# Input LayerNorm gain/bias loading and Vector-engine tidying in a fused attention, retention and PEER layer

A Trainium2 kernel in raw Bass, reviewed for correctness before it was run.

## The reference

~~~python
import math
import jax, jax.numpy as jnp
from jax import lax
import numpy as np
D_MODEL = 2048
BATCH = 1
SEQ = 256
DEPTH = 1
N_META = 16
BLOCK = 128
PAD = BLOCK - N_META
ATT_WIDTH = D_MODEL // 2
ATT_HEAD_DIM = 64
ATT_Q_HEADS = ATT_WIDTH // ATT_HEAD_DIM
ATT_KV_HEADS = 2
ATT_GROUP = ATT_Q_HEADS // ATT_KV_HEADS
ATT_KV_WIDTH = ATT_KV_HEADS * ATT_HEAD_DIM
WINDOW = 128
ROPE_THETA = 10000.0
RET_WIDTH = D_MODEL - ATT_WIDTH
RET_HEAD_DIM = 256
RET_HEADS = RET_WIDTH // RET_HEAD_DIM
MIX_WIDTH = ATT_WIDTH + RET_WIDTH
SPLITS = [ATT_WIDTH,
          ATT_WIDTH + ATT_KV_WIDTH,
          ATT_WIDTH + 2 * ATT_KV_WIDTH,
          ATT_WIDTH + 2 * ATT_KV_WIDTH + RET_WIDTH,
          ATT_WIDTH + 2 * ATT_KV_WIDTH + 2 * RET_WIDTH,
          ATT_WIDTH + 2 * ATT_KV_WIDTH + 3 * RET_WIDTH]
IN_COLS = ATT_WIDTH + 2 * ATT_KV_WIDTH + 4 * RET_WIDTH
PEER_HEADS = 8
PEER_N_KEYS = 128
PEER_N_EXPERTS = PEER_N_KEYS * PEER_N_KEYS
PEER_D_KEY = 256
PEER_HALF = PEER_D_KEY // 2
PEER_TOPK = 16
PEER_TOKEN_BLOCK = 128
DEEPNORM_ALPHA = (2 * DEPTH) ** 0.25
DEEPNORM_BETA = (8 * DEPTH) ** -0.25
LN_EPS = 1e-5
GN_EPS = 1e-5
NEG = -1e30
kernel_name = "hymba_swa_sink_retnet_peer_deepnorm"
def layer_norm(x, g, b):
    xf = x.astype(jnp.float32)
    mu = jnp.mean(xf, axis=-1, keepdims=True)
    var = jnp.mean(jnp.square(xf - mu), axis=-1, keepdims=True)
    y = (xf - mu) * lax.rsqrt(var + LN_EPS) * g.astype(jnp.float32) + b.astype(jnp.float32)
    return y.astype(x.dtype)
def rope(t, pos):
    dh = t.shape[-1]
    inv = ROPE_THETA ** (-jnp.arange(0, dh, 2, dtype=jnp.float32) / dh)
    ang = pos.astype(jnp.float32)[:, None] * inv[None, :]
    cos = jnp.cos(ang)[None, :, None, :]
    sin = jnp.sin(ang)[None, :, None, :]
    tf = t.astype(jnp.float32)
    t1, t2 = tf[..., : dh // 2], tf[..., dh // 2:]
    return jnp.concatenate([t1 * cos - t2 * sin, t2 * cos + t1 * sin], axis=-1).astype(t.dtype)
def sliding_window_attention(q, k, v, sinks):
    B, Lp = q.shape[0], q.shape[1]
    nb = Lp // BLOCK
    qb = q.reshape(B, nb, BLOCK, ATT_KV_HEADS, ATT_GROUP, ATT_HEAD_DIM).astype(jnp.float32)
    def with_prev(t):
        tb = t.reshape(B, nb, BLOCK, ATT_KV_HEADS, ATT_HEAD_DIM).astype(jnp.float32)
        prev = jnp.concatenate([jnp.zeros_like(tb[:, :1]), tb[:, :-1]], axis=1)
        return jnp.concatenate([prev, tb], axis=2)
    kb, vb = with_prev(k), with_prev(v)
    scores = jnp.einsum('bnqhgd,bnkhd->bnhgqk', qb, kb) * (ATT_HEAD_DIM ** -0.5)
    blk = jnp.arange(nb)[:, None] * BLOCK
    qpos = blk + jnp.arange(BLOCK)[None, :]
    kpos = blk - BLOCK + jnp.arange(2 * BLOCK)[None, :]
    diff = qpos[:, :, None] - kpos[:, None, :]
    mask = (diff >= 0) & (diff < WINDOW) & (kpos[:, None, :] >= PAD)
    scores = jnp.where(mask[None, :, None, None], scores, NEG)
    sink = sinks.astype(jnp.float32).reshape(1, 1, ATT_KV_HEADS, ATT_GROUP, 1, 1)
    m = jnp.maximum(jnp.max(scores, axis=-1, keepdims=True), sink)
    p = jnp.exp(scores - m)
    denom = jnp.sum(p, axis=-1, keepdims=True) + jnp.exp(sink - m)
    p = p / denom
    out = jnp.einsum('bnhgqk,bnkhd->bnqhgd', p, vb)
    return out.reshape(B, Lp, ATT_Q_HEADS * ATT_HEAD_DIM).astype(q.dtype)
def chunkwise_retention(q, k, v):
    B, Lp = q.shape[0], q.shape[1]
    nb = Lp // BLOCK
    log_gamma = jnp.log(1.0 - 2.0 ** (-5.0 - jnp.arange(RET_HEADS, dtype=jnp.float32)))
    idx = jnp.arange(BLOCK, dtype=jnp.float32)
    rel = idx[:, None] - idx[None, :]
    inner_decay = jnp.where(rel[None] >= 0,
                            jnp.exp(jnp.maximum(rel, 0.0)[None] * log_gamma[:, None, None]), 0.0)
    q_decay = jnp.exp((idx[None, :] + 1.0) * log_gamma[:, None])[:, :, None]
    k_decay = jnp.exp((BLOCK - 1.0 - idx[None, :]) * log_gamma[:, None])[:, :, None]
    chunk_decay = jnp.exp(BLOCK * log_gamma)[:, None, None]
    def to_chunks(t):
        return t.astype(jnp.float32).reshape(B, nb, BLOCK, RET_HEADS, t.shape[-1]).transpose(1, 0, 3, 2, 4)
    qs, ks, vs = to_chunks(q), to_chunks(k * (RET_HEAD_DIM ** -0.5)), to_chunks(v)
    def step(state, inp):
        qc, kc, vc = inp
        att = jnp.einsum('bhid,bhjd->bhij', qc, kc) * inner_decay
        o = jnp.einsum('bhij,bhje->bhie', att, vc) + jnp.einsum('bhid,bhde->bhie', qc * q_decay, state)
        state = state * chunk_decay + jnp.einsum('bhjd,bhje->bhde', kc * k_decay, vc)
        return state, o
    state0 = jnp.zeros((B, RET_HEADS, RET_HEAD_DIM, v.shape[-1]), jnp.float32)
    _, o = lax.scan(step, state0, (qs, ks, vs))
    return o.transpose(1, 0, 3, 2, 4).reshape(B, Lp, RET_HEADS, v.shape[-1])
def hybrid_mixer(h, w_in, sinks, w_out, pos, key_valid):
    B, Lp, _ = h.shape
    proj = h @ w_in
    aq, ak, av, rq, rk, rv, rg = jnp.split(proj, SPLITS, axis=-1)
    aq = rope(aq.reshape(B, Lp, ATT_Q_HEADS, ATT_HEAD_DIM), pos)
    ak = rope(ak.reshape(B, Lp, ATT_KV_HEADS, ATT_HEAD_DIM), pos)
    av = av.reshape(B, Lp, ATT_KV_HEADS, ATT_HEAD_DIM)
    att_out = sliding_window_attention(aq, ak, av, sinks)
    rq = rope(rq.reshape(B, Lp, RET_HEADS, RET_HEAD_DIM), pos)
    rk = rope((rk * key_valid).reshape(B, Lp, RET_HEADS, RET_HEAD_DIM), pos)
    rv = rv.reshape(B, Lp, RET_HEADS, RET_HEAD_DIM)
    ret = chunkwise_retention(rq, rk, rv)
    mu = jnp.mean(ret, axis=-1, keepdims=True)
    var = jnp.mean(jnp.square(ret - mu), axis=-1, keepdims=True)
    ret = ((ret - mu) * lax.rsqrt(var + GN_EPS)).reshape(B, Lp, RET_WIDTH)
    ret_out = (jax.nn.silu(rg.astype(jnp.float32)) * ret).astype(h.dtype)
    mixed = jnp.concatenate([att_out, ret_out], axis=-1)
    return mixed @ w_out
def peer(h, wq, subkeys, u_tab, v_tab):
    B, Lp, D = h.shape
    T = B * Lp
    t = h.reshape(T, D)
    q = (t @ wq).reshape(T, PEER_HEADS, 2, PEER_HALF).astype(jnp.float32)
    s = jnp.einsum('thpc,hpnc->thpn', q, subkeys.astype(jnp.float32))
    sv, si = lax.top_k(s, PEER_TOPK)
    cand = (sv[:, :, 0, :, None] + sv[:, :, 1, None, :]).reshape(T, PEER_HEADS, PEER_TOPK * PEER_TOPK)
    fv, fi = lax.top_k(cand, PEER_TOPK)
    i1 = jnp.take_along_axis(si[:, :, 0], fi // PEER_TOPK, axis=-1)
    i2 = jnp.take_along_axis(si[:, :, 1], fi % PEER_TOPK, axis=-1)
    ids = (i1 * PEER_N_KEYS + i2).reshape(T, PEER_HEADS * PEER_TOPK)
    gates = jax.nn.softmax(fv, axis=-1).reshape(T, PEER_HEADS * PEER_TOPK)
    nblk = T // PEER_TOKEN_BLOCK
    def expert_block(args):
        tb, idb, gb = args
        u = jnp.take(u_tab, idb, axis=0)
        a = jax.nn.gelu(jnp.einsum('td,ted->te', tb, u).astype(jnp.float32), approximate=False)
        vv = jnp.take(v_tab, idb, axis=0)
        return jnp.einsum('te,ted->td', (gb * a).astype(vv.dtype), vv)
    out = lax.map(expert_block, (t.reshape(nblk, PEER_TOKEN_BLOCK, D),
                                 ids.reshape(nblk, PEER_TOKEN_BLOCK, -1),
                                 gates.reshape(nblk, PEER_TOKEN_BLOCK, -1)))
    return out.reshape(B, Lp, D).astype(h.dtype)
def setup_inputs(seed: int = 0) -> dict:
    key = jax.random.key(seed)
    ks = jax.random.split(key, 16)
    nrm = lambda k, shape: jax.random.normal(k, shape, jnp.float32)
    x = nrm(ks[0], (BATCH, SEQ, D_MODEL))
    meta_tokens = nrm(ks[1], (N_META, D_MODEL))
    ln_in_g = 1.0 + 0.02 * nrm(ks[2], (D_MODEL,))
    ln_in_b = 0.02 * nrm(ks[3], (D_MODEL,))
    beta = DEEPNORM_BETA
    col_scale = jnp.concatenate([
        jnp.ones((ATT_WIDTH + ATT_KV_WIDTH,), jnp.float32),
        jnp.full((ATT_KV_WIDTH,), beta, jnp.float32),
        jnp.ones((2 * RET_WIDTH,), jnp.float32),
        jnp.full((RET_WIDTH,), beta, jnp.float32),
        jnp.ones((RET_WIDTH,), jnp.float32)])
    w_in = nrm(ks[4], (DEPTH, D_MODEL, IN_COLS)) * (D_MODEL ** -0.5) * col_scale
    att_sinks = 0.5 * nrm(ks[5], (DEPTH, ATT_Q_HEADS))
    w_out = nrm(ks[6], (DEPTH, MIX_WIDTH, D_MODEL)) * (MIX_WIDTH ** -0.5) * beta
    ln_mix_g = 1.0 + 0.02 * nrm(ks[7], (DEPTH, D_MODEL))
    ln_mix_b = 0.02 * nrm(ks[8], (DEPTH, D_MODEL))
    peer_wq = nrm(ks[9], (DEPTH, D_MODEL, PEER_HEADS * PEER_D_KEY)) * (D_MODEL ** -0.5)
    peer_subkeys = nrm(ks[10], (DEPTH, PEER_HEADS, 2, PEER_N_KEYS, PEER_HALF)) * (PEER_HALF ** -0.5)
    peer_u = nrm(ks[11], (DEPTH, PEER_N_EXPERTS, D_MODEL)) * (D_MODEL ** -0.5)
    peer_v = nrm(ks[12], (DEPTH, PEER_N_EXPERTS, D_MODEL)) * beta
    ln_ffn_g = 1.0 + 0.02 * nrm(ks[13], (DEPTH, D_MODEL))
    ln_ffn_b = 0.02 * nrm(ks[14], (DEPTH, D_MODEL))
    return {"x": x, "meta_tokens": meta_tokens, "ln_in_g": ln_in_g, "ln_in_b": ln_in_b,
            "w_in": w_in, "att_sinks": att_sinks, "w_out": w_out,
            "ln_mix_g": ln_mix_g, "ln_mix_b": ln_mix_b,
            "peer_wq": peer_wq, "peer_subkeys": peer_subkeys, "peer_u": peer_u, "peer_v": peer_v,
            "ln_ffn_g": ln_ffn_g, "ln_ffn_b": ln_ffn_b}
def reference(x, meta_tokens, ln_in_g, ln_in_b, w_in, att_sinks, w_out, ln_mix_g, ln_mix_b,
              peer_wq, peer_subkeys, peer_u, peer_v, ln_ffn_g, ln_ffn_b):
    B = x.shape[0]
    pad = jnp.zeros((B, PAD, D_MODEL), x.dtype)
    meta = jnp.broadcast_to(meta_tokens.astype(x.dtype)[None], (B, N_META, D_MODEL))
    h = jnp.concatenate([pad, meta, x], axis=1)
    Lp = h.shape[1]
    slot = jnp.arange(Lp, dtype=jnp.int32)
    pos = slot - PAD
    key_valid = (slot >= PAD)[None, :, None].astype(x.dtype)
    h = layer_norm(h, ln_in_g, ln_in_b)
    for l in range(DEPTH):
        mix = hybrid_mixer(h, w_in[l], att_sinks[l], w_out[l], pos, key_valid)
        h = layer_norm(DEEPNORM_ALPHA * h + mix, ln_mix_g[l], ln_mix_b[l])
        ffn = peer(h, peer_wq[l], peer_subkeys[l], peer_u[l], peer_v[l])
        h = layer_norm(DEEPNORM_ALPHA * h + ffn, ln_ffn_g[l], ln_ffn_b[l])
    return h[:, BLOCK:]
_drawn_inputs = setup_inputs
def setup_inputs(seed=0):
    import zlib
    import numpy as np
    out = dict(_drawn_inputs(seed))
    spreads = {}
    factors = {'att_sinks': 8.0, 'ln_ffn_g': 2.779, 'ln_ffn_b': 2.788}
    for name, (base, spread) in spreads.items():
        noise = np.random.default_rng([zlib.crc32(name.encode()), seed]).standard_normal(out[name].shape)
        drawn = base * np.exp(spread * noise) if base else spread * noise
        out[name] = __import__('jax').numpy.asarray(drawn.astype(out[name].dtype))
    for name, factor in factors.items():
        out[name] = (out[name] * factor).astype(out[name].dtype)
    return out
~~~

## The kernel before

This version passed the check below.

Parts that the change does not touch are left out, as marked.

~~~python
import math
from contextlib import ExitStack
import concourse.bass as bass
from concourse import mybir
F32 = mybir.dt.float32
F32R = mybir.dt.float32r
U32 = mybir.dt.uint32
ALU = mybir.AluOpType
ACT = mybir.ActivationFunctionType
AX = mybir.AxisListType
P = 128
D = 2048
KC = D // P
META = 16
TILES = 2
TOK = TILES * P
KEYS = META + TOK
GCOLS = 512
QK = 2
LOADS = KC // QK
LATE = 3 * LOADS // 4
NRAW, NSPLIT = 4, 6
STAGES = 3
AQ_HEADS, AHD = 16, 64
RET_HEADS, RHD = 4, 256
COL_AK = AQ_HEADS * AHD
COL_RET = COL_AK + 4 * AHD
LN_EPS = 1e-5
ALPHA = 2.0 ** 0.25
NEG = -1e30
NORM_TILES = (TILES, 1, TILES, TILES)
PH, TOPK, NKEY = 8, 16, 128
PICKS = PH * TOPK
PARTS = PH
SLOTS = (8, 4)
OCT = 8
TURNS = TOPK // OCT
GROUP = 4
PAIR = GROUP // 2
BANKS = 4
GRID_BANKS = 2
ROUNDS = P // (BANKS * GROUP)
FILLS = BANKS * 2
POOL_FILLS = (3, 7)
HOT_SLOTS = 3
V_RAW, V_SPLIT = 4, 2
C_ROPE_A = 0
C_ROPE_R = C_ROPE_A + 3 * 64
C_MASK = C_ROPE_R + 3 * 256
C_DECAY = C_MASK + 144 + 256
C_END = C_DECAY + RET_HEADS * 2 * TOK
# ... lines 52 to 59 left out
GROUPS = projection_groups()
# ... lines 61 to 85 left out
SCHED = schedule()
# ... lines 87 to 140 left out
PLAN = Plan()
def build(nc, x, meta, ln_in_g, ln_in_b, w_in, sinks, w_out, ln_mix_g, ln_mix_b, wq, subkeys,
          peer_u, peer_v, ln_ffn_g, ln_ffn_b, consts, ident_c, iota_c, out):
    with ExitStack() as ctx:
        sem = lambda name: ctx.enter_context(nc.semaphore(name))
        def at(name, shape, offset, dt=F32):
            return nc.alloc_sbuf_tensor_at(name, [P] + shape, dt, offset=offset)
        small = lambda name, shape, dt=F32: ctx.enter_context(nc.sbuf_tensor(name, [P] + shape, dt))
# ... lines 149 to 161 left out
        KB = 1024
# ... lines 163 to 205 left out
        U = [at(f"U{i}", [D], r) for i, r in enumerate((r_tail, r_tail + 8 * KB, r_hT, r_hT + 8 * KB)
# ... lines 207 to 221 left out
        h_saved = nc.dram_tensor("h_saved", (TOK, D), F32, kind="Internal").ap()
        def psum(name, dt=F32):
            return ctx.enter_context(nc.psum_tensor(name, [P, 512], dt))
        pj = [psum(f"pj{i}") for i in range(4)]
        tb = [psum(f"tb{i}") for i in range(2)]
        db = [psum(f"db{i}") for i in range(2)]
        consts_in = sem("consts_in")
        x_in = [sem(f"x_in{i}") for i in range(3)]
        gb_in = sem("gb_in")
        raw_in = [sem(f"raw_in{i}") for i in range(NRAW)]
        hi_done = sem("hi_done")
        lo_done = {"pool": sem("lo_done_pool"), "dve": sem("lo_done_dve")}
        w_used = sem("w_used")
        saved, back = sem("saved"), sem("back")
        tables_in = sem("tables_in")
        pj_full = sem("pj_full")
        pj_read = {"dve": sem("pj_read_dve"), "act": sem("pj_read_act")}
        t_full, t_hi = sem("t_full"), sem("t_hi")
        t_read = {"dve": sem("t_read_dve"), "act": sem("t_read_act")}
        d_full, d_read = sem("d_full"), sem("d_read")
        stage_full = sem("stage_full")
        dve_step = sem("dve_step")
        act_step = sem("act_step")
        norm_var, norm_sd = sem("norm_var"), sem("norm_sd")
        ln_part, ln_done = sem("ln_part"), sem("ln_done")
        soft_max, soft_exp, soft_prob = sem("soft_max"), sem("soft_exp"), sem("soft_prob")
        ret_gated = sem("ret_gated")
        gate_ready, keys_taken = sem("gate_ready"), sem("keys_taken")
        gvar, gsd = sem("gvar"), sem("gsd")
        picks_ready = sem("picks_ready")
        fexp_in, fexp_out = sem("fexp_in"), sem("fexp_out")
        def rope_tab(kind, b, n):
            half = AHD // 2 if kind[0] == "a" else RHD // 2
            o = (C_ROPE_A if kind[0] == "a" else C_ROPE_R) + b * 2 * half
            return consts_sb[0:n, o:o + half], consts_sb[0:n, o + half:o + 2 * half]
        mask = [consts_sb[:, C_MASK:C_MASK + 144], consts_sb[:, C_MASK + 144:C_MASK + 400]]
        decay = consts_sb[:, C_DECAY:C_END].rearrange("p (h m q) -> p h m q", h=RET_HEADS, m=2)
        rows = lambda b: META if b == 2 else P
        spots = {0: (0, P), 1: (P, TOK), 2: (TOK, KEYS)}
        keyspots = {2: (0, META), 0: (META, META + P), 1: (META + P, KEYS)}
        lo = [0, META]
        nkeys = [META + P, TOK]
        loads = [(w_in, c0, n, q) for _, c0, n, _ in GROUPS for q in range(LOADS)]
        loads += [(src, g * GCOLS, GCOLS, q) for src in (w_out, wq) for g in range(4) for q in range(LOADS)]
        first_out = len(GROUPS) * LOADS
        first_wq = first_out + 4 * LOADS
        last_unit = [PLAN.unit[("proj", g, GROUPS[g][3][-1])] for g in range(len(GROUPS))]
        last_unit += [PLAN.unit[(kind, g, b)] for kind, b in (("out", 1), ("pq", 3)) for g in range(4)]
        def wait_used(eng, n):
# ... lines 271 to 279 left out
        def split_rest(eng, n):
            cols = loads[n][2]
            eng.tensor_tensor(w_lo[:, n % NSPLIT, :, 0:cols], w_raw[:, n % NRAW, :, 0:cols],
                              w_hi[:, n % NSPLIT, :, 0:cols].bitcast(F32), ALU.subtract).then_inc(lo_done[lo_by(n)], 1)
        def wait_t_read(eng, t):
            last, count = PLAN.t_read[t]
# ... lines 286 to 295 left out
        alpha_ready, seeded = sem("alpha_ready"), sem("seeded")
        v_in = [sem(f"v_in{i}") for i in range(V_RAW)]
        g_rounded = sem("g_rounded")
        v_added = sem("v_added")
        v_rounded, v_split, v_used = sem("v_rounded"), sem("v_split"), sem("v_used")
        out_done = sem("out_done")
        acc = [tb + db, pj]
        by_key = lambda n: qT[:, n, :].rearrange("p (m k) -> p m k", m=16)
        sv, si, sif = by_key(0), by_key(1).bitcast(U32), by_key(2)
        fv = qT[:, 3, 0:PICKS].rearrange("p (m k) -> p m k", m=8)
        fi = qT[:, 3, PICKS:].bitcast(U32).rearrange("p (m k) -> p m k", m=8)
        by_half = lambda n: qT[:, n, :].rearrange("p (s m k) -> p s m k", s=2, m=8)
        fab, fabf = by_half(4).bitcast(U32), by_half(5)
        block = ctx.enter_context(nc.Block())
        @block.sync
        def _(sp):
            sp.dma_start(h[:, 0, :], x[0:P, :]).then_inc(x_in[0], 16)
            sp.dma_start(h[:, 1, :], x[P:TOK, :]).then_inc(x_in[1], 16)
            sp.dma_start(gb[:, 0, :], ln_in_g.partition_broadcast(P)).then_inc(gb_in, 16)
            sp.dma_start(gb[:, 1, :], ln_in_b.partition_broadcast(P)).then_inc(gb_in, 16)
            sp.dma_start(ident[:, :], ident_c).then_inc(consts_in, 16)
            sp.dma_start(xm, meta).then_inc(x_in[2], 16)
            sp.dma_start(iota[:, :], iota_c).then_inc(consts_in, 16)
            sp.dma_start(sink[:, :], sinks.partition_broadcast(P)).then_inc(consts_in, 16)
            for n, (src, c0, cols, q) in enumerate(loads):
                if n >= NRAW:
                    wait_split(sp, n - NRAW)
                sp.dma_start(w_raw[:, n % NRAW, :, 0:cols],
                             src[q * QK * P:(q + 1) * QK * P, c0:c0 + cols]
                             .rearrange("(k p) c -> p k c", p=P)).then_inc(raw_in[n % NRAW], 16)
                if n == NRAW + NSPLIT - 1:
                    sp.wait_ge(ln_part, 4 * TILES)
                    sp.wait_ge(ln_done, 1)
                    sp.dma_start(consts_sb[:, :], consts).then_inc(tables_in, 16)
                    for tile in range(TILES):
                        sp.dma_start(h_saved[tile * P:(tile + 1) * P, :], h[:, tile, :]).then_inc(saved, 16)
                if n == first_out + LATE + NSPLIT - 1:
                    sp.wait_ge(d_full, PLAN.d[("retO", 3)][0] + 1)
                    sp.wait_ge(ret_gated, 4)
                    sp.wait_ge(saved, 32)
                    for tile in range(TILES):
                        sp.dma_start(h[:, tile, :], h_saved[tile * P:(tile + 1) * P, :]).then_inc(back, 16)
                    sp.dma_start(gb[:, 0, :], ln_mix_g.partition_broadcast(P)).then_inc(gb_in, 16)
                    sp.dma_start(gb[:, 1, :], ln_mix_b.partition_broadcast(P)).then_inc(gb_in, 16)
                if n > first_wq and (n % LOADS == 0 or n == len(loads) - 1):
                    sub = (n - first_wq) // LOADS - (n % LOADS == 0)
                    if sub:
# ... lines 343 to 348 left out
            for k in range(V_RAW):
# ... lines 350 to 353 left out
                if k == 3:
                    sp.wait_ge(hot_used, 2 + TILES * ROUNDS * FILLS)
                load_chunk(k, k)
            for first, end in ((1, 16), (16, NKEY // V_RAW)):
# ... lines 358 to 361 left out
                if first == 1:
                    sp.wait_ge(v_split, 16)
                    sp.dma_start(gb_last[:, 0, :], ln_ffn_g.partition_broadcast(P)).then_inc(gb_in, 16)
                    sp.dma_start(gb_last[:, 1, :], ln_ffn_b.partition_broadcast(P)).then_inc(gb_in, 16)
            for tile in range(TILES):
                for half in range(2):
                    cols = slice(half * D // 2, (half + 1) * D // 2)
                    sp.wait_ge(ln_part, 4 * (2 * TILES + tile) + 2 * half + 2)
                    sp.dma_start(out[tile * P:(tile + 1) * P, cols], result[:, tile, cols]).then_inc(out_done, 16)
            sp.wait_ge(out_done, 32 * TILES)
        @block.tensor
        def _(pe):
# ... lines 374 to 382 left out
            def d_bank(d):
                if d >= 2:
                    pe.wait_ge(d_read, d - 1)
                return db[d % 2]
            def product(units, group, q0, q1, lhs, rows_of, cols, ready=None):
                for q in range(q0, q1):
                    n = group * LOADS + q
# ... lines 390 to 406 left out
            for job in SCHED:
# ... lines 408 to 448 left out
                elif kind == "attS":
                    _, g, tile = job
                    if (g, tile) == (0, 0):
                        wait_t_read(pe, PLAN.t[("rope", 2, 2)][0])
                    for i, d in enumerate(PLAN.d[job]):
                        bank = d_bank(d)
# ... lines 455 to 492 left out
                elif kind == "retS":
                    hd = job[1]
                    c = 2 * (hd % 2)
                    d0, d1 = PLAN.d[job]
                    wait_t_read(pe, PLAN.t[("rope", 4 if hd < 2 else 8, 2)][0])
                    bank = d_bank(d0)
                    for k in range(2):
# ... lines 500 to 578 left out
            for e in ("act", "dve"):
                pe.wait_ge(t_read[e], max(n for last, n in PLAN.t_read if last == e))
            pe.wait_ge(d_read, sum(map(len, PLAN.d.values())))
            pe.wait_ge(pj_read["act"], PLAN.freed[-1]["act"])
            def seed(tile, c):
                return nc.tensor.matmul(acc[tile][c][:, :], alphaI[:, :], h[:, tile, c * 512:(c + 1) * 512],
                                        start=True, stop=False, skip_group_check=True)
            for tile in range(TILES):
# ... lines 587 to 600 left out
                with pe.Fori(0, ROUNDS) as i:
                    r = i + tile * ROUNDS
                    for b in range(BANKS):
                        pe.wait_ge(grid_read, r * BANKS + b + 1)
                        bank = pj[b % GRID_BANKS]
                        for f in range(2):
                            g = 2 * b + f
                            if tile == 0:
                                pe.wait_ge(hot_full[0], i * FILLS + g + 1)
                                src = hot[0][f]
                            elif g in POOL_FILLS:
                                m = POOL_FILLS.index(g)
                                pe.wait_ge(hot_full[0], i * len(POOL_FILLS) + (ROUNDS * FILLS + m + 1))
                                src = hot[0][m]
                            else:
                                m = sum(x not in POOL_FILLS for x in range(g))
                                pe.wait_ge(hot_full[1], i * (FILLS - len(POOL_FILLS)) + m + 1)
                                src = hot[1][m % HOT_SLOTS]
                            for j in range(PAIR):
# ... lines 620 to 641 left out
        def _(act):
# ... lines 643 to 655 left out
            def round_weights(until):
                for n in range(rounded[0], min(until, len(loads))):
# ... lines 658 to 660 left out
                    cols = loads[n][2]
                    nc.scalar.copy(w_hi[:, n % NSPLIT, :, 0:cols], w_raw[:, n % NRAW, :, 0:cols]).then_inc(hi_done, 1)
                    rounded[0] = n + 1
            for job in SCHED:
# ... lines 665 to 689 left out
                elif kind == "rope":
# ... lines 691 to 702 left out
                    dst = {"aq": lambda: qT[:, 4 * g:4 * g + 4, b * P:(b + 1) * P],
                           "akv": lambda: kT[:, :, k0:k1],
                           "rq": lambda: rqT[:, :, b * P:(b + 1) * P],
                           "rk": lambda: rkT[:, :, k0:k1]}[gk]()
                    nc.scalar.copy(dst, src).then_inc(t_read["act"], 1)
                elif kind == "copy":
                    _, g, b = job
# ... lines 710 to 716 left out
                    if GROUPS[g][0] == "akv":
                        act.wait_ge(pj_read["dve"], PLAN.freed[u]["dve"])
                        nc.scalar.copy(av[0:n, b, :], pj[u % 4][0:n, P:2 * P]).then_inc(pj_read["act"], 1)
                    elif GROUPS[g][0] == "rv":
                        nc.scalar.copy(rv[0:n, b, :], pj[u % 4][0:n, :]).then_inc(pj_read["act"], 1)
                    else:
                        nc.scalar.activation(rg[:, b, :], pj[u % 4][:, :], ACT.Silu).then_inc(pj_read["act"], 1)
                elif kind == "attS":
                    _, g, tile = job
# ... lines 726 to 731 left out
                elif kind == "attO":
                    _, g, tile = job
                    n0 = META if tile == 0 else P
                    for pair, t in enumerate(PLAN.t[job]):
# ... lines 736 to 738 left out
                        if tile == 0:
                            nc.scalar.copy(dst[0:META, :, 0, :], src[0:META, :, 0, :])
                            nc.scalar.copy(dst[:, :, 1, :], src[:, :, 1, :]).then_inc(t_read["act"], 1)
                        else:
                            nc.scalar.copy(dst, src).then_inc(t_read["act"], 1)
                elif kind == "retO":
                    act.wait_ge(gvar, job[1] + 1)
# ... lines 746 to 758 left out
                elif kind == "pq":
                    for b in range(4):
                        u = PLAN.unit[("pq", job[1], b)]
                        act.wait_ge(pj_full, u + 1)
                        nc.scalar.copy(pqT[:, 4 * job[1] + b, :], pj[u % 4][:, 0:TOK]).then_inc(pj_read["act"], 1)
                elif kind == "ps":
                    _, tile, b = job
                    if (tile, b) == (1, 0):
                        act.wait_ge(keys_taken, PARTS)
                    u = PLAN.unit[job]
                    act.wait_ge(pj_full, u + 1)
                    nc.scalar.copy(work[:, b * 512:(b + 1) * 512], pj[u % 4][:, :]).then_inc(pj_read["act"], 1)
            def turn_over(tile):
                act.wait_ge(u_free, SLOTS[0] + (tile + 1) * PICKS)
# ... lines 773 to 777 left out
            def copy_grids(r, tile, first):
                for b in range(BANKS):
                    act.wait_ge(hot_used, 2 + r * FILLS + 2 * b + 2)
                    nc.scalar.copy(grid[:, :, bass.ds(first + b * GROUP, GROUP)].rearrange("p a t -> p t a"),
                                   pj[b % GRID_BANKS][:, :].rearrange("p (t a) -> p t a", t=GROUP)).then_inc(grid_read, 1)
            gate_exp(0)
            turn_over(0)
            for r in range(ROUNDS):
                if r == ROUNDS - 2:
                    gate_exp(1)
                copy_grids(r, 0, r * BANKS * GROUP)
            def round_rows(k, loaded, used=None):
                act.wait_ge(v_in[k], loaded * 16)
                if used is not None:
# ... lines 792 to 837 left out
        def norm_columns(parts, gain_bias, done):
# ... lines 839 to 842 left out
            for dst, src, n, tile, cols in parts:
                nc.vector.scalar_tensor_tensor(out=dst, in0=dst, scalar=rstd[0:n, 1, tile:tile + 1],
                                               in1=gain_bias[0:n, 1, cols], op0=ALU.mult, op1=ALU.add).then_inc(done, 1)
        @block.vector
        def _(dve):
            def best_keys(tile, part):
# ... lines 849 to 861 left out
                both = slice(2 * part, 2 * part + 2)
                nc.vector.tensor_copy(sif[:, both, :], si[:, both, :]).then_inc(keys_taken, 1)
            def picks(tile, part):
                dve.wait_ge(keys_taken, tile * PARTS + part + 1)
                m, m0 = part, 2 * part
                a, b = sv[:, m0, :], sv[:, m0 + 1, :]
# ... lines 868 to 871 left out
                best, where = fv[:, m, :], fi[:, m, :]
                link(nc.vector.max(best[:, 0:8], cand))
                nc.vector.max_index(where[:, 0:8], best[:, 0:8], cand)
                link(nc.vector.match_replace(rest, best[:, 0:8], cand, -3e38))
                link(nc.vector.max(best[:, 8:16], rest))
                link(nc.vector.max_index(where[:, 8:16], best[:, 8:16], rest))
                nc.vector.tensor_tensor(by_pick(gates[:, tile, :])[:, m, :], best, best[:, 0:1].to_broadcast([P, TOPK]),
# ... lines 879 to 881 left out
                link(nc.vector.tensor_copy(fabf[:, :, m, :], fab[:, :, m, :]))
                every = [P, 2, 16, 16]
                e = square[:, :, :].rearrange("p s (k r) -> p s k r", k=TOPK)
                link(nc.vector.tensor_tensor(e, fabf[:, :, m, :].unsqueeze(3).to_broadcast(every),
                                             iota[:, 0:TOPK].unsqueeze(1).unsqueeze(1).to_broadcast(every), ALU.is_equal))
                link(nc.vector.tensor_tensor(e, e, sif[:, m0:m0 + 2, :].unsqueeze(2).to_broadcast(every), ALU.mult))
                sub = halves[:, tile, :, m * TOPK:(m + 1) * TOPK]
                link(nc.vector.reduce_sum(sub, e, AX.X))
                nc.vector.scalar_tensor_tensor(out=by_pick(ids[:, tile, :])[:, m, :], in0=sub[:, 0, :],
                                               scalar=float(NKEY), in1=sub[:, 1, :],
                                               op0=ALU.mult, op1=ALU.add).then_inc(picks_ready, 1)
            by_pick = lambda t: t.rearrange("p (m k) -> p m k", m=PH)
            def norm_gates(tile):
                dve.wait_ge(fexp_out, tile + 1)
                gv = by_pick(gates[:, tile, :])
                link(nc.vector.reduce_sum(gsum[:, 0, :], gv, AX.X))
                link(nc.vector.reciprocal(gsum[:, 1, :], gsum[:, 0, :]))
                link(nc.vector.tensor_tensor(gv, gv, gsum[:, 1, :].unsqueeze(2).to_broadcast([P, PH, TOPK]), ALU.mult))
            def rope(src, dst, heads, half, cos, sin, n, twice):
                r = lambda a: a[0:n, 0:heads * 2 * half].rearrange("p (a s c) -> p a s c", a=heads, s=2)
                bc = lambda tab: tab.unsqueeze(1).unsqueeze(1).to_broadcast([n, heads, 2, half])
                a, b = r(ropeA), r(ropeB)
                s4 = src.rearrange("p (a s c) -> p a s c", a=heads, s=2)
                nc.vector.tensor_tensor(a, s4, bc(cos), ALU.mult)
                ins = nc.vector.tensor_tensor(b, s4, bc(sin), ALU.mult)
                ins.then_inc(pj_read["dve"], 1)
                return a, b
            def ln_rest(t, part, src):
                dve.wait_ge(t_hi, PLAN.t_split[t] + 1)
                nc.vector.tensor_tensor(hT_lo[part], src, hT[part].bitcast(F32), ALU.subtract).then_inc(t_read["dve"], 1)
            split = [0]
            def split_weights(until):
                for n in range(split[0], min(until, len(loads))):
                    if lo_by(n) == "dve":
                        dve.wait_ge(hi_done, n + 1)
                        split_rest(nc.vector, n)
                    split[0] = n + 1
            for job in SCHED:
                kind = job[0]
                if kind == "out":
                    split_weights((len(GROUPS) + job[1]) * LOADS + job[3] + NSPLIT)
                elif kind == "pq":
                    split_weights((len(GROUPS) + 4 + job[1] + 1) * LOADS + NSPLIT)
                if kind == "ln" and job[1] == "meta":
                    t = PLAN.t[job][0]
                    part = (slice(None), slice(None), slice(TOK, KEYS))
                    ln_rest(t, part, tb[t % 2][:, 0:KC * META].rearrange("p (k n) -> p k n", k=KC))
                elif kind == "ln":
                    if job[1] == "in":
                        for tile in range(TILES):
                            dve.wait_ge(x_in[tile], 16)
                            for c in range(4):
                                last = nc.vector.bn_stats(stats[:, tile, c, :], h[:, tile, c * 512:(c + 1) * 512])
                        link(last)
                        norm_rows(0)
                        dve.wait_ge(gb_in, 32)
                    else:
                        norm_rows(2)
                        dve.wait_ge(gb_in, 64)
                    def rests(q):
                        for tile in range(TILES):
                            t = PLAN.t[job][TILES * q + tile]
                            part = (slice(None), slice(4 * q, 4 * q + 4), slice(*spots[tile]))
                            ln_rest(t, part, tb[t % 2][:, :].rearrange("p (k n) -> p k n", k=4))
                    for q in range(4):
                        cols = slice(512 * q, 512 * q + 512)
                        norm_columns([(h[:, tile, cols], h[:, tile, cols], P, tile, cols) for tile in range(TILES)],
                                     gb, ln_part)
                        if q:
                            rests(q - 1)
                    rests(3)
                    if job[1] == "in":
                        dve.wait_ge(x_in[2], 16)
                        for c in range(4):
                            last = nc.vector.bn_stats(stats[0:META, 0, c, :], xm[:, c * 512:(c + 1) * 512])
                        link(last)
                        norm_rows(1, META)
                        norm_columns([(xm, xm, META, 0, slice(None))], gb, ln_done)
                elif kind == "retT":
                    t = PLAN.t[job][0]
                    part = (slice(None), slice(8 + 2 * job[1], 10 + 2 * job[1]), slice(None))
                    dve.wait_ge(t_hi, PLAN.t_split[t] + 1)
                    nc.vector.tensor_tensor(mixT_lo[part].rearrange("p c (t n) -> p t c n", t=2),
                                            tb[t % 2][:, :].rearrange("p (t c n) -> p t c n", t=2, c=2),
                                            mixT[part].bitcast(F32).rearrange("p c (t n) -> p t c n", t=2),
                                            ALU.subtract).then_inc(t_read["dve"], 1)
                elif kind == "turn":
                    _, g, b = job
                    gk = GROUPS[g][0]
                    u = PLAN.unit[("proj", g, b)]
                    n = rows(b)
                    half = AHD // 2 if gk[0] == "a" else RHD // 2
                    heads = {"aq": 8, "akv": 2, "rq": 2, "rk": 2}[gk]
                    cos, sin = rope_tab(gk, b, n)
                    if g == 0 and b == 0:
                        dve.wait_ge(tables_in, 16)
                    dve.wait_ge(pj_full, u + 1)
                    a, bb = rope(pj[u % 4][0:n, 0:heads * 2 * half], None, heads, half, cos, sin, n, gk == "akv")
                    dve.wait_ge(pj_read["dve"], PLAN.freed[u]["dve"])
                    s = PLAN.stage[job]
                    if s >= STAGES:
                        dve.wait_ge(t_full, PLAN.stage_t[s - STAGES] + 1)
                    st = stage[0:n, s % STAGES, :]
                    if gk == "akv":
                        o = st[:, 0:2 * P].rearrange("p (a t s c) -> p a t s c", a=2, t=2, s=2)
                        for copy in range(2):
                            nc.vector.tensor_tensor(o[:, :, copy, 0, :], a[:, :, 0, :], bb[:, :, 1, :], ALU.subtract)
                            last = nc.vector.tensor_tensor(o[:, :, copy, 1, :], a[:, :, 1, :], bb[:, :, 0, :], ALU.add)
                    else:
                        o = st.rearrange("p (a s c) -> p a s c", a=heads, s=2)
                        nc.vector.tensor_tensor(o[:, :, 0, :], a[:, :, 0, :], bb[:, :, 1, :], ALU.subtract)
                        last = nc.vector.tensor_tensor(o[:, :, 1, :], a[:, :, 1, :], bb[:, :, 0, :], ALU.add)
                    last.then_inc(stage_full, 1)
                    dve.wait_ge(stage_full, s + 1)
                elif kind == "attS":
                    _, g, tile = job
# ... lines 998 to 1001 left out
                    if n:
                        before = ("attO", (n - 1) // 2, (n - 1) % 2)
                        dve.wait_ge(t_full, PLAN.t[before][3] + 1)
                    for i, d in enumerate(PLAN.d[job]):
                        dve.wait_ge(d_full, d + 1)
# ... lines 1007 to 1014 left out
                    sk = sink[:, 8 * g:8 * g + 8]
                    link(nc.vector.tensor_tensor(mx[:, 1, :], mx[:, 1, :], sk, ALU.max))
                    link(nc.vector.tensor_scalar_mul(mx[:, 0, :], mx[:, 1, :], -1.0))
                    nc.vector.tensor_tensor(mx[:, 1, :], sk, mx[:, 0, :], ALU.add).then_inc(soft_max, 1)
# ... lines 1019 to 1070 left out
                elif kind == "out" and job[3] == LOADS:
# ... lines 1072 to 1074 left out
                    for b in range(TILES):
                        u = PLAN.unit[("out", g, b)]
                        dve.wait_ge(pj_full, u + 1)
                        hs = h[:, b, g * GCOLS:(g + 1) * GCOLS]
                        nc.vector.scalar_tensor_tensor(out=hs, in0=hs, scalar=ALPHA, in1=pj[u % 4][:, :],
                                                       op0=ALU.mult, op1=ALU.add).then_inc(pj_read["dve"], 1)
                        dve.wait_ge(pj_read["dve"], PLAN.freed[u]["dve"])
# ... lines 1082 to 1087 left out
            for j in range(TILES * PARTS):
                tile = j // PARTS
                after = divmod(j + 2, PARTS) if j + 2 < TILES * PARTS else None
                for turn in range(TURNS):
                    for n in range((j * TURNS + turn) * OCT, (j * TURNS + turn + 1) * OCT):
                        slot = n % SLOTS[tile]
                        row = U[slot][:, :]
                        before = tile * (PICKS // SLOTS[0])
                        dve.wait_ge(u_in[slot], (before + (n - tile * PICKS) // SLOTS[tile] + 1) * 16)
                        nc.vector.tensor_tensor_reduce(out=row, in0=row, in1=h[:, tile, :], scale=1.0,
                                                       scalar=0.0, op0=ALU.mult, op1=ALU.add,
                                                       accum_out=dots[:, n:n + 1]).then_inc(u_free, 1)
                    if turn == 0 and after:
                        best_keys(*after)
                if j % PARTS == PARTS - 2:
                    norm_gates(tile)
                if j % PARTS == PARTS - 1:
                    dve.wait_ge(gelus, tile + 1)
                    d = dots[:, tile * PICKS:(tile + 1) * PICKS]
                    nc.vector.tensor_tensor(d, d, gates[:, tile, :], ALU.mult).then_inc(weights, 1)
                if after:
                    picks(*after)
            dve.wait_ge(turned_ready, 2)
            mine = [f for f in range(FILLS) if f not in POOL_FILLS]
            with dve.Fori(0, ROUNDS) as i:
                take_lot(nc.vector, lot[1], lot_taken[1], i, i)
                for m, f in enumerate(mine):
                    before = mine[m - HOT_SLOTS] if m >= HOT_SLOTS else mine[m - HOT_SLOTS + len(mine)] - FILLS
                    dve.wait_ge(hot_used, i * FILLS + (2 + ROUNDS * FILLS + before + 1))
                    fill_hot(nc.vector, lot[1], hot[1][m % HOT_SLOTS], f, range(PAIR), hot_full[1])
                dve.wait_ge(hot_full[1], (i + 1) * len(mine))
            def split_chunk(c, k):
                dve.wait_ge(v_rounded, c + 1)
                nc.vector.tensor_tensor(v_lo[k % V_SPLIT][:, :], v_raw[k][:, :], v_hi[k % V_SPLIT][:, :].bitcast(F32),
                                        ALU.subtract)
                dve.wait_ge(g_rounded, c + 1)
                nc.vector.tensor_tensor(g_lo[:, k % V_SPLIT, :], grid[:, bass.ds(c, 1), :].rearrange("p a t -> p (a t)"),
                                        g_hi[:, k % V_SPLIT, :].bitcast(F32), ALU.subtract).then_inc(v_split, 1)
            with dve.Fori(0, NKEY // V_RAW) as i:
                for k in range(V_RAW):
                    split_chunk(i * V_RAW + k, k)
            for tile in range(TILES):
                dve.wait_ge((v_added, v_used)[tile], NKEY)
                for c in range(4):
                    last = nc.vector.bn_stats(stats[:, tile, c, :], acc[tile][c][:, :])
            link(last)
            norm_rows(3)
            dve.wait_ge(gb_in, 96)
            for tile in range(TILES):
                for half in range(2):
                    groups = [(c, slice(512 * c, 512 * c + 512)) for c in (2 * half, 2 * half + 1)]
                    norm_columns([(result[:, tile, cols], acc[tile][c][:, :], P, tile, cols) for c, cols in groups],
                                 gb_last, ln_part)
        @block.gpsimd
        def _(pool):
            for n in range(len(loads)):
                if lo_by(n) == "pool":
                    pool.wait_ge(hi_done, n + 1)
                    split_rest(nc.gpsimd, n)
            nc.gpsimd.engine_nop().then_inc(u_free, SLOTS[0])
            nc.gpsimd.engine_nop().then_inc(hot_used, 2)
            nc.gpsimd.engine_nop().then_inc(grid_read, GRID_BANKS)
            ids_flat = ids[:, :, :].rearrange("p t n -> p (t n)")
            def gather(n, turn, k, slots):
                pool.wait_ge(u_free, n * OCT + (k + 1 + SLOTS[0] - slots))
                nc.gpsimd.sem_inc(slot_seen, 1)
                nc.gpsimd.indirect_dma_start(
                    out=U[k % slots][:, :], out_offset=None, in_=peer_u,
                    in_offset=bass.IndirectOffsetOnAxis(ap=idq[:, turn, k:k + 1], axis=0)
                ).then_inc(u_in[k % slots], 16)
            for tile in range(TILES):
                with pool.Fori(0, PARTS) as i:
                    part = i + tile * PARTS
                    pool.wait_ge(picks_ready, part + 1)
                    for turn in range(TURNS):
# ... lines 1163 to 1165 left out
                        for k in range(OCT):
                            if tile == 0 and turn == 0 and k == 2:
                                pool.wait_ge(pj_full, PLAN.unit[("pq", 3, 3)] + 1)
                            gather(n, turn, k, SLOTS[tile])
                            if tile == 1:
                                if turn == 0 and k == 0:
                                    pool.wait_ge(turned_ready, 1)
                                    take_lot(nc.gpsimd, lot[0], lot_taken[0], i, i)
                                f = turn * (OCT // PAIR) + k // PAIR
                                if k % PAIR == 0:
                                    pool.wait_ge(hot_used, i * FILLS + f + 1)
                                    nc.gpsimd.sem_inc(slot_seen, 1)
                                fill_hot(nc.gpsimd, lot[0], hot[0][f % 2], f, (k % PAIR,), hot_full[0])
                    if tile == 1:
                        pool.wait_ge(hot_full[0], (i + 1) * FILLS)
                        nc.gpsimd.sem_inc(slot_seen, 1)
            pool.wait_ge(turned_ready, 2)
            with pool.Fori(0, ROUNDS) as i:
                take_lot(nc.gpsimd, lot[0], lot_taken[0], i + ROUNDS, i)
                for m, f in enumerate(POOL_FILLS):
                    pool.wait_ge(hot_used, i * FILLS + (2 + ROUNDS * FILLS - FILLS + f + 1))
                    nc.gpsimd.sem_inc(slot_seen, 1)
                    fill_hot(nc.gpsimd, lot[0], hot[0][m], f, range(PAIR), hot_full[0])
                pool.wait_ge(hot_full[0], i * len(POOL_FILLS) + (ROUNDS * FILLS + len(POOL_FILLS)))
                nc.gpsimd.sem_inc(slot_seen, 1)
def constants():
# ... lines 1192 to 1214 left out
    return c, np.eye(P, dtype=f), np.tile(np.arange(P, dtype=f), (P, 1))
def kernel(x, meta_tokens, ln_in_g, ln_in_b, w_in, att_sinks, w_out, ln_mix_g, ln_mix_b,
# ... lines 1217 to 1233 left out
    for name, value in given.items():
        arrays["in_" + name] = a = np.ascontiguousarray(value)
        args.append(nc.dram_tensor("in_" + name, a.shape, mybir.dt.from_np(a.dtype), kind="ExternalInput").ap())
    out = nc.dram_tensor("layer_out", (TOK, D), F32, kind="ExternalOutput").ap()
# ... lines 1238 to 1241 left out
~~~

## The change

The gain and bias rows of the input LayerNorm are loaded in two column halves, so that the Vector engine can normalise the first 1024 columns before the second half has arrived. The waits on `gb_in` for the later norms are raised to match the two extra transfers. The change also removes an unused semaphore and unused arguments of `rope`. It restates the slot-reuse predecessor in the hot-slot loop so that it holds for any number of fills per round.

~~~diff
--- before.py
+++ after.py
@@ -245,9 +245,9 @@
         norm_var, norm_sd = sem("norm_var"), sem("norm_sd")
         ln_part, ln_done = sem("ln_part"), sem("ln_done")
         soft_max, soft_exp, soft_prob = sem("soft_max"), sem("soft_exp"), sem("soft_prob")
         ret_gated = sem("ret_gated")
-        gate_ready, keys_taken = sem("gate_ready"), sem("keys_taken")
+        keys_taken = sem("keys_taken")
         gvar, gsd = sem("gvar"), sem("gsd")
         picks_ready = sem("picks_ready")
         fexp_in, fexp_out = sem("fexp_in"), sem("fexp_out")
         def rope_tab(kind, b, n):
@@ -310,10 +310,11 @@
         @block.sync
         def _(sp):
             sp.dma_start(h[:, 0, :], x[0:P, :]).then_inc(x_in[0], 16)
             sp.dma_start(h[:, 1, :], x[P:TOK, :]).then_inc(x_in[1], 16)
-            sp.dma_start(gb[:, 0, :], ln_in_g.partition_broadcast(P)).then_inc(gb_in, 16)
-            sp.dma_start(gb[:, 1, :], ln_in_b.partition_broadcast(P)).then_inc(gb_in, 16)
+            for cols in (slice(0, D // 2), slice(D // 2, D)):
+                sp.dma_start(gb[:, 0, cols], ln_in_g[cols].partition_broadcast(P)).then_inc(gb_in, 16)
+                sp.dma_start(gb[:, 1, cols], ln_in_b[cols].partition_broadcast(P)).then_inc(gb_in, 16)
             sp.dma_start(ident[:, :], ident_c).then_inc(consts_in, 16)
             sp.dma_start(xm, meta).then_inc(x_in[2], 16)
             sp.dma_start(iota[:, :], iota_c).then_inc(consts_in, 16)
             sp.dma_start(sink[:, :], sinks.partition_broadcast(P)).then_inc(consts_in, 16)
@@ -896,9 +897,9 @@
                 gv = by_pick(gates[:, tile, :])
                 link(nc.vector.reduce_sum(gsum[:, 0, :], gv, AX.X))
                 link(nc.vector.reciprocal(gsum[:, 1, :], gsum[:, 0, :]))
                 link(nc.vector.tensor_tensor(gv, gv, gsum[:, 1, :].unsqueeze(2).to_broadcast([P, PH, TOPK]), ALU.mult))
-            def rope(src, dst, heads, half, cos, sin, n, twice):
+            def rope(src, heads, half, cos, sin, n):
                 r = lambda a: a[0:n, 0:heads * 2 * half].rearrange("p (a s c) -> p a s c", a=heads, s=2)
                 bc = lambda tab: tab.unsqueeze(1).unsqueeze(1).to_broadcast([n, heads, 2, half])
                 a, b = r(ropeA), r(ropeB)
                 s4 = src.rearrange("p (a s c) -> p a s c", a=heads, s=2)
@@ -933,19 +934,20 @@
                             for c in range(4):
                                 last = nc.vector.bn_stats(stats[:, tile, c, :], h[:, tile, c * 512:(c + 1) * 512])
                         link(last)
                         norm_rows(0)
-                        dve.wait_ge(gb_in, 32)
                     else:
                         norm_rows(2)
-                        dve.wait_ge(gb_in, 64)
+                        dve.wait_ge(gb_in, 96)
                     def rests(q):
                         for tile in range(TILES):
                             t = PLAN.t[job][TILES * q + tile]
                             part = (slice(None), slice(4 * q, 4 * q + 4), slice(*spots[tile]))
                             ln_rest(t, part, tb[t % 2][:, :].rearrange("p (k n) -> p k n", k=4))
                     for q in range(4):
                         cols = slice(512 * q, 512 * q + 512)
+                        if job[1] == "in" and q % 2 == 0:
+                            dve.wait_ge(gb_in, 32 + 16 * q)
                         norm_columns([(h[:, tile, cols], h[:, tile, cols], P, tile, cols) for tile in range(TILES)],
                                      gb, ln_part)
                         if q:
                             rests(q - 1)
@@ -975,9 +977,9 @@
                     cos, sin = rope_tab(gk, b, n)
                     if g == 0 and b == 0:
                         dve.wait_ge(tables_in, 16)
                     dve.wait_ge(pj_full, u + 1)
-                    a, bb = rope(pj[u % 4][0:n, 0:heads * 2 * half], None, heads, half, cos, sin, n, gk == "akv")
+                    a, bb = rope(pj[u % 4][0:n, 0:heads * 2 * half], heads, half, cos, sin, n)
                     dve.wait_ge(pj_read["dve"], PLAN.freed[u]["dve"])
                     s = PLAN.stage[job]
                     if s >= STAGES:
                         dve.wait_ge(t_full, PLAN.stage_t[s - STAGES] + 1)
@@ -1111,9 +1113,10 @@
             mine = [f for f in range(FILLS) if f not in POOL_FILLS]
             with dve.Fori(0, ROUNDS) as i:
                 take_lot(nc.vector, lot[1], lot_taken[1], i, i)
                 for m, f in enumerate(mine):
-                    before = mine[m - HOT_SLOTS] if m >= HOT_SLOTS else mine[m - HOT_SLOTS + len(mine)] - FILLS
+                    last = max(x for x in range(len(mine)) if x % HOT_SLOTS == m % HOT_SLOTS)
+                    before = mine[m - HOT_SLOTS] if m >= HOT_SLOTS else mine[last] - FILLS
                     dve.wait_ge(hot_used, i * FILLS + (2 + ROUNDS * FILLS + before + 1))
                     fill_hot(nc.vector, lot[1], hot[1][m % HOT_SLOTS], f, range(PAIR), hot_full[1])
                 dve.wait_ge(hot_full[1], (i + 1) * len(mine))
             def split_chunk(c, k):
@@ -1131,9 +1134,9 @@
                 for c in range(4):
                     last = nc.vector.bn_stats(stats[:, tile, c, :], acc[tile][c][:, :])
             link(last)
             norm_rows(3)
-            dve.wait_ge(gb_in, 96)
+            dve.wait_ge(gb_in, 128)
             for tile in range(TILES):
                 for half in range(2):
                     groups = [(c, slice(512 * c, 512 * c + 512)) for c in (2 * half, 2 * half + 1)]
                     norm_columns([(result[:, tile, cols], acc[tile][c][:, :], P, tile, cols) for c, cols in groups],
~~~

## The check

The check is the build for the chip, then a run in the instruction-level simulator with its race detector on. The run must end, and the outputs must be finite and agree with the reference within bounds. The ways it can end:

A. it passes
B. a data race: two accesses to the same memory (SBUF, PSUM or DRAM) that nothing orders, a PSUM bank conflict among them
C. a semaphore race: a wait that different increments can meet, or an increment or clear that is not ordered with a wait and can change what the wait sees
D. deadlock or hang: instructions wait on each other for ever, whether the build finds the cycle, the simulator stops, or the run times out
E. NaN or inf turns up in an output or on the way
F. wrong values: finite, but they differ from the reference by more than the check allows
G. a read of memory that was never written or still holds another tile's data, or an access out of bounds
H. the build refuses the kernel: no space, an operand or instruction that the hardware rules do not allow, or a check of the builder such as low-precision accumulation
I. the chip stops the program with an error

## The review, before the run

**gain/bias load, the place that deserves the least trust.** The sync engine now issues four DMAs back to back: gain and bias for columns 0–1023, then gain and bias for columns 1024–2047. All four end in `.then_inc(gb_in, 16)`, and nothing between them waits. The reader is `norm_columns` on the Vector engine, behind `dve.wait_ge(gb_in, 32 + 16 * q)`, which means 32 at q = 0 and 64 at q = 2.

The wait for 64 is sound, because 64 is the total of everything issued so far. The next gb transfers come much later, behind `ln_done` and `ret_gated`.

The wait for 32 is not sound. Four transfers worth 64 are in flight, and any 32 of those increments satisfy it. The DMA page of the Trainium skill says that a transfer's 16 counts come from engines that finish independently. It also says that two transfers in flight on one semaphore can meet a wait meant for the first.

With numbers: if eight engines finish their shares of all four transfers, the count is 8 × 4 = 32. The other eight engines may not yet have landed any of the first half. Counting whole transfers, the two second-half loads also make 32. Issuing all four from the same queue does not order their completions.

The old code waited for 32 with exactly 32 outstanding, so this hazard is new. Elsewhere the visible code keeps to one semaphore per separately awaited transfer (`x_in[0..2]`, `raw_in[n % NRAW]`, `u_in[slot]`, `v_in[k]`) or waits for the full sum (`saved` at 32, `out_done` at `32 * TILES`). A detector that checks which increments can meet a wait should report `gb_in` here. The underlying hazard is a read of `gb[:, 0:2, 0:1024]` unordered with its DMA write, so the same fault could be reported as a data race instead. If the model completes one queue in order, the run passes.

**Later gb totals.** There are 64 increments at the start, 32 for `ln_mix_*` and 32 for `ln_ffn_*`. The waits of 96 and 128 match these sums, and each is the full amount issued by then. Safe.

**gb reuse.** The mix load overwrites `gb` only after the sync engine has passed `ln_part`, `ln_done` and later `ret_gated`. Safe.

**Column coverage.** q = 0 and 1 read columns 0–1023, and q = 2 and 3 read 1024–2047. The meta norm uses `slice(None)` after the wait for 64. Shapes of `gb[:, 0, cols]` and the broadcast slice are both [128, 1024]. Safe.

**Wait placement.** The q = 0 wait now follows `norm_rows(0)` and the definition of `rests`. That is still before any read of gb. The "mix" path keeps its single wait. No cycle appears, since the sync engine issues these loads without waiting on anything.

**Hot-slot predecessor.** `mine` is [0, 1, 2, 4, 5, 6] and `HOT_SLOTS` is 3. For m = 0, 1, 2 the new `last` is 3, 4, 5, so `before` is 4−8, 5−8, 6−8. The old index `m - 3 + 6` gives the same values. For m ≥ 3 the expression is unchanged. Safe.

**Name `last`.** It is reused for an integer, but the final `bn_stats` loop reassigns it before `link(last)`. Safe.

**`rope` signature.** The one visible call is updated to six arguments, and the dropped `dst` and `twice` were unused in the body shown. Safe.

**`gate_ready`.** No visible line uses it. A use in an omitted part would stop the build, but the gates are ordered by `fexp_in` and `fexp_out`. Small risk.

**Numerics, PSUM, uninitialised reads.** The arithmetic and the banks are unchanged. Wrong or unwritten gain values could follow only from the early wait.

Chances: A 0.16, B 0.09, C 0.69, D 0.01, E 0.01, F 0.01, G 0.01, H 0.02, I 0.00.

Forecast: C.

## The result

The version failed with a semaphore race.

~~~text
SemaphoreRace: DVE (I-5000) waits for semaphore $104 gb_in >= 32, which can be met by SP (I-112) (incremented it to 16), SP (I-113) (incremented it to 32) and also by SP (I-114) (incremented it to 48), SP (I-115) (incremented it to 64): on hardware the wait may pass after either.
~~~

## The repair

A later version passed the same check. Against the failing version:

~~~diff
--- before.py
+++ after.py
@@ -222,18 +222,19 @@
         h_saved = nc.dram_tensor("h_saved", (TOK, D), F32, kind="Internal").ap()
         def psum(name, dt=F32):
             return ctx.enter_context(nc.psum_tensor(name, [P, 512], dt))
         pj = [psum(f"pj{i}") for i in range(4)]
         tb = [psum(f"tb{i}") for i in range(2)]
         db = [psum(f"db{i}") for i in range(2)]
         consts_in = sem("consts_in")
         x_in = [sem(f"x_in{i}") for i in range(3)]
         gb_in = sem("gb_in")
+        gb_half_in = [sem(f"gb_half_in{i}") for i in range(2)]
         raw_in = [sem(f"raw_in{i}") for i in range(NRAW)]
         hi_done = sem("hi_done")
         lo_done = {"pool": sem("lo_done_pool"), "dve": sem("lo_done_dve")}
         w_used = sem("w_used")
         saved, back = sem("saved"), sem("back")
         tables_in = sem("tables_in")
         pj_full = sem("pj_full")
         pj_read = {"dve": sem("pj_read_dve"), "act": sem("pj_read_act")}
         t_full, t_hi = sem("t_full"), sem("t_hi")
@@ -305,21 +306,21 @@
         fv = qT[:, 3, 0:PICKS].rearrange("p (m k) -> p m k", m=8)
         fi = qT[:, 3, PICKS:].bitcast(U32).rearrange("p (m k) -> p m k", m=8)
         by_half = lambda n: qT[:, n, :].rearrange("p (s m k) -> p s m k", s=2, m=8)
         fab, fabf = by_half(4).bitcast(U32), by_half(5)
         block = ctx.enter_context(nc.Block())
         @block.sync
         def _(sp):
             sp.dma_start(h[:, 0, :], x[0:P, :]).then_inc(x_in[0], 16)
             sp.dma_start(h[:, 1, :], x[P:TOK, :]).then_inc(x_in[1], 16)
-            for cols in (slice(0, D // 2), slice(D // 2, D)):
-                sp.dma_start(gb[:, 0, cols], ln_in_g[cols].partition_broadcast(P)).then_inc(gb_in, 16)
-                sp.dma_start(gb[:, 1, cols], ln_in_b[cols].partition_broadcast(P)).then_inc(gb_in, 16)
+            for half, cols in enumerate((slice(0, D // 2), slice(D // 2, D))):
+                sp.dma_start(gb[:, 0, cols], ln_in_g[cols].partition_broadcast(P)).then_inc(gb_half_in[half], 16)
+                sp.dma_start(gb[:, 1, cols], ln_in_b[cols].partition_broadcast(P)).then_inc(gb_half_in[half], 16)
             sp.dma_start(ident[:, :], ident_c).then_inc(consts_in, 16)
             sp.dma_start(xm, meta).then_inc(x_in[2], 16)
             sp.dma_start(iota[:, :], iota_c).then_inc(consts_in, 16)
             sp.dma_start(sink[:, :], sinks.partition_broadcast(P)).then_inc(consts_in, 16)
             for n, (src, c0, cols, q) in enumerate(loads):
                 if n >= NRAW:
                     wait_split(sp, n - NRAW)
                 sp.dma_start(w_raw[:, n % NRAW, :, 0:cols],
                              src[q * QK * P:(q + 1) * QK * P, c0:c0 + cols]
@@ -931,28 +932,28 @@
                     if job[1] == "in":
                         for tile in range(TILES):
                             dve.wait_ge(x_in[tile], 16)
                             for c in range(4):
                                 last = nc.vector.bn_stats(stats[:, tile, c, :], h[:, tile, c * 512:(c + 1) * 512])
                         link(last)
                         norm_rows(0)
                     else:
                         norm_rows(2)
-                        dve.wait_ge(gb_in, 96)
+                        dve.wait_ge(gb_in, 32)
                     def rests(q):
                         for tile in range(TILES):
                             t = PLAN.t[job][TILES * q + tile]
                             part = (slice(None), slice(4 * q, 4 * q + 4), slice(*spots[tile]))
                             ln_rest(t, part, tb[t % 2][:, :].rearrange("p (k n) -> p k n", k=4))
                     for q in range(4):
                         cols = slice(512 * q, 512 * q + 512)
                         if job[1] == "in" and q % 2 == 0:
-                            dve.wait_ge(gb_in, 32 + 16 * q)
+                            dve.wait_ge(gb_half_in[q // 2], 32)
                         norm_columns([(h[:, tile, cols], h[:, tile, cols], P, tile, cols) for tile in range(TILES)],
                                      gb, ln_part)
                         if q:
                             rests(q - 1)
                     rests(3)
                     if job[1] == "in":
                         dve.wait_ge(x_in[2], 16)
                         for c in range(4):
                             last = nc.vector.bn_stats(stats[0:META, 0, c, :], xm[:, c * 512:(c + 1) * 512])
@@ -1129,19 +1130,19 @@
             with dve.Fori(0, NKEY // V_RAW) as i:
                 for k in range(V_RAW):
                     split_chunk(i * V_RAW + k, k)
             for tile in range(TILES):
                 dve.wait_ge((v_added, v_used)[tile], NKEY)
                 for c in range(4):
                     last = nc.vector.bn_stats(stats[:, tile, c, :], acc[tile][c][:, :])
             link(last)
             norm_rows(3)
-            dve.wait_ge(gb_in, 128)
+            dve.wait_ge(gb_in, 64)
             for tile in range(TILES):
                 for half in range(2):
                     groups = [(c, slice(512 * c, 512 * c + 512)) for c in (2 * half, 2 * half + 1)]
                     norm_columns([(result[:, tile, cols], acc[tile][c][:, :], P, tile, cols) for c, cols in groups],
                                  gb_last, ln_part)
         @block.gpsimd
         def _(pool):
             for n in range(len(loads)):
                 if lo_by(n) == "pool":
~~~

## Which parts matter

Each of these was run through the same check:

- the repair without its part at lines 314 to 316 (from `for cols in (slice(0, D // 2), slice(D // 2, D)):`) of the failing version: deadlocked ("DeadlockException: Deadlock detected! / simulate(): machine quiescent with 57 timeline(s) still parked — deadlock: /   core 0 I-125: parked on SemWait { wait: SyncWait { sync_type: semaphore, id: 112, ant_name: Some("lo_done_pool"), wait_mode: sem_ge_imm, wait_value: Some(1), wait_reg: None }, receive_overhead_ns: 0 }")
- the repair without its part at lines 940 to 940 (from `dve.wait_ge(gb_in, 96)`) of the failing version: deadlocked ("DeadlockException: Deadlock detected! / simulate(): machine quiescent with 25 timeline(s) still parked — deadlock: /   core 0 I-2899: parked on SemWait { wait: SyncWait { sync_type: semaphore, id: 132, ant_name: Some("ln_part"), wait_mode: sem_ge_imm, wait_value: Some(9), wait_reg: None }, receive_overhead_ns: 12 }")
- the repair without its part at lines 949 to 949 (from `dve.wait_ge(gb_in, 32 + 16 * q)`) of the failing version: deadlocked ("DeadlockException: Deadlock detected! / simulate(): machine quiescent with 57 timeline(s) still parked — deadlock: /   core 0 I-125: parked on SemWait { wait: SyncWait { sync_type: semaphore, id: 112, ant_name: Some("lo_done_pool"), wait_mode: sem_ge_imm, wait_value: Some(1), wait_reg: None }, receive_overhead_ns: 0 }")
- the repair without its part at lines 1138 to 1138 (from `dve.wait_ge(gb_in, 128)`) of the failing version: deadlocked ("DeadlockException: Deadlock detected! / simulate(): machine quiescent with 17 timeline(s) still parked — deadlock: /   core 0 I-569: parked on SemWait { wait: SyncWait { sync_type: semaphore, id: 132, ant_name: Some("ln_part"), wait_mode: sem_ge_imm, wait_value: Some(18), wait_reg: None }, receive_overhead_ns: 0 }")
- only the part of the repair at lines 231 to 231 (from `raw_in = [sem(f"raw_in{i}") for i in range(NRAW)]`) of the failing version: failed with a semaphore race, as before
- only the part of the repair at lines 940 to 940 (from `dve.wait_ge(gb_in, 96)`) of the failing version: failed with a semaphore race, as before

## Why

**The fault.** The sync engine issues four transfers in a row from the loop `for cols in (slice(0, D // 2), slice(D // 2, D)):`. Each ends in `.then_inc(gb_in, 16)`, and no wait stands between them. Two carry gain and bias for columns 0–1023, and two carry columns 1024–2047. Up to 64 counts can therefore be on their way to one semaphore.

The Vector engine reads the first half behind `dve.wait_ge(gb_in, 32 + 16 * q)`, which is 32 at q = 0. The intended meaning is that the two first-half transfers have landed. The value 32 does not say that, because any 32 of the 64 counts satisfy the wait. Two whole second-half transfers would do it, and so would half of the counts of each of the four.

The message lists exactly this. SP I-112 and I-113 bring the count to 16 and 32, and I-114 and I-115 "also" can meet the wait, at 48 and 64. The version before the change waited for 32 with only two transfers outstanding, so the value was the full sum. Splitting the load turned it into a partial sum.

The wait at q = 2 is for 64, the full sum of what has been issued by then. The message does not name it. The waits for 96 and 128 are also full sums by count. The failing run does not show how the checker would judge them.

**The repair.** `gb_half_in` gives each half its own semaphore. The two loads of a half increment `gb_half_in[half]`, and the norm waits for `gb_half_in[q // 2]` at 32. Each of these two waits asks for all that its semaphore can receive, and only the transfers it guards can meet it. This removes the hazard and does not merely quieten the checker. The overlap of norming the first half while the second loads is kept.

The parts depend on one another, as the runs show:

- With the increments left on `gb_in`, the waits on `gb_half_in` are never met, and the run deadlocks.
- With the old wait at line 949, the Vector engine stands at `gb_in >= 32`. The first increments of `gb_in` are then the `ln_mix_*` loads. In the sync engine's order they come after `sp.wait_ge(ln_part, 4 * TILES)`, which needs the norm columns that follow the Vector engine's wait. The run deadlocks.
- `gb_in` now receives 32 for `ln_mix_*` and 32 for `ln_ffn_*`, 64 in all. The old waits for 96 and 128 can never be met, and keeping either one deadlocks. In the 128 case the printed wait is `ln_part` at 18. That is the sync engine's first output wait, 4 × 4 + 2, and it needs the norm columns that come after the stuck wait.

Declaring the new semaphores alone, or lowering line 940 alone, leaves the race as before. The new waits of 32 and 64 on `gb_in` are renumbering that follows from moving four increments away. They are needed, but they are not the cause.

The repair does not touch the removed `gate_ready`, the shorter `rope` signature or the new `last` in the hot-slot loop, and the later version passed with them. They have nothing to do with the fault.

**Not settled.** In the two runs parked on `lo_done_pool`, only one of 57 parked waits is printed and the lines around it are left out. The full chain there is not shown. Keeping one semaphore and waiting for 64 at q = 0 should also remove the race, at the cost of the overlap; this was not run.

## On a chip

Yes, it can do harm: the norm may multiply and add with gain or bias values that have not landed yet, giving wrong columns of `h` with no error. The Trainium skill's DMA page says that a transfer's counts come from engines that finish independently, and reports stale reads on trn2 when two transfers in flight shared a semaphore. Whether this kernel's timing would ever expose it was not run on a chip.

## The review in hindsight

The review named the fault and chose its letter. The deciding step was to set the wait against everything in flight: "Four transfers worth 64 are in flight, and any 32 of those increments satisfy it." Comparing with the old version, which waited for 32 "with exactly 32 outstanding", showed why the hazard was new. Its count for `mine` fits the repair, which leaves the hot-slot lines alone and passes. Its sums of 96 and 128 fit it too: the repair lowers both waits by the 64 counts that it moves away.

One sentence was wrong: "If the model completes one queue in order, the run passes." The message shows the four increments taking the count to 16, 32, 48 and 64 in issue order, and the checker still objected. It judges which increments could meet the wait, not the order that the simulation happened to produce. The review had already said that one queue does not order completions, so this escape deserved less weight.

## What to carry to other kernels

When a load is split into pieces so that work can start on the first piece, look at the semaphore the pieces share. A wait for part of the sum in flight does not say which pieces have landed, even when all were issued from one queue. Give each separately awaited piece its own semaphore, or wait for the full sum of all that can have been issued on it by then. After moving increments to another semaphore, recount every later wait on the old one: two such waits left at their old values each deadlocked.
